# A change to a kernel

A Trainium2 kernel in Tile. Each change is traced through the code before it is run; then its result is given, and at the end why.

## The inputs

From the reference program:

~~~python
D_MODEL = 1024
BATCH = 1
SEQ = 1024
DEPTH = 1
DEC_BATCH = 8
DEC_SEQ = 1
PAST_LEN = 8192
PAGE_SIZE = 128
D_SSD = D_MODEL
SSD_HEADDIM = 64
H_SSD = D_SSD // SSD_HEADDIM
SSD_GROUPS = 2
SSD_STATE = 128
CONV_K = 4
CONV_DIM = D_SSD + 2 * SSD_GROUPS * SSD_STATE
SSD_CHUNK = 128
D_RWKV = D_MODEL
HD_RWKV = 64
H_RWKV = D_RWKV // HD_RWKV
W_RANK = 64
A_RANK = 64
G_RANK = 128
RWKV_PROJ = 3 * D_RWKV + W_RANK + A_RANK + G_RANK
RWKV_LN_EPS = 64e-5
D_IN = D_SSD + CONV_DIM + H_SSD + RWKV_PROJ + 2 * D_MODEL
N_MEM = 256
MEM_HEADS = 4
MEM_HD = D_MODEL // MEM_HEADS
N_KEYS = 128
N_EXPERTS = N_KEYS * N_KEYS
PEER_HEADS = 8
PEER_DKEY = 256
PEER_HALF = PEER_DKEY // 2
PEER_TOPK = 16
PEER_BLOCK = 128
NORM_EPS = 1e-6
kernel_name = 'hybrid_ssd_rwkv7_peer_decode_step'
~~~

The reference program's inputs, by name, type and shape:

~~~text
x_prompt: float32 [1, 1024, 1024]
x_sample: float32 [8, 1, 1024]
mem_prompt: float32 [1, 256, 1024]
state_ssm: float32 [1, 8, 16, 64, 128]
state_conv: float32 [1, 8, 3, 1536]
state_wkv: float32 [1, 8, 16, 64, 64]
state_shift: float32 [1, 8, 3328]
cache_mem_k: float32 [1, 8, 256, 4, 256]
cache_mem_v: float32 [1, 8, 256, 4, 256]
norm_mix_w: float32 [1, 1024]
w_in: float32 [1, 1024, 7952]
conv_w: float32 [1, 4, 1536]
conv_b: float32 [1, 1536]
dt_bias: float32 [1, 16]
a_log: float32 [1, 16]
d_skip: float32 [1, 16]
ssd_norm_w: float32 [1, 1024]
rwkv_mu: float32 [1, 3328]
rwkv_w0: float32 [1, 1024]
rwkv_w2: float32 [1, 64, 1024]
rwkv_a0: float32 [1, 1024]
rwkv_a2: float32 [1, 64, 1024]
rwkv_g2: float32 [1, 128, 1024]
rwkv_k_k: float32 [1, 1024]
rwkv_k_a: float32 [1, 1024]
rwkv_r_k: float32 [1, 16, 64]
rwkv_ln_w: float32 [1, 1024]
rwkv_ln_b: float32 [1, 1024]
w_out: float32 [1, 1024, 1024]
norm_mem_w: float32 [1, 1024]
mem_norm_w: float32 [1, 1024]
w_mk: float32 [1, 1024, 1024]
w_mv: float32 [1, 1024, 1024]
w_mq: float32 [1, 1024, 1024]
w_mo: float32 [1, 1024, 1024]
norm_ffn_w: float32 [1, 1024]
w_pq: float32 [1, 1024, 2048]
sub_keys: float32 [1, 8, 2, 128, 128]
expert_u: float32 [1, 16384, 1024]
expert_v: float32 [1, 16384, 1024]
norm_final_w: float32 [1024]
~~~

## The kernel

This version passes the check below. Parts that the changes do not touch are left out, as marked.

~~~python
import math
from contextlib import ExitStack
import concourse.bass as bass
from concourse import mybir
from concourse._compat import with_exitstack
F32 = mybir.dt.float32
F32R = mybir.dt.float32r
I32 = mybir.dt.int32
U32 = mybir.dt.uint32
BF = mybir.dt.bfloat16
AF = mybir.ActivationFunctionType
OP = mybir.AluOpType
AX = mybir.AxisListType
P = 128
D = 1024
NS = 8
GROUPS = ((0, 2), (2, 2), (4, 2), (6, 2))
TMAX = 256
Z0, XBC0, DT0, RW0, GS0, GR0 = 0, 1024, 2560, 2576, 5904, 6928
EC = math.exp(-0.5)
NCAND = 50
ROWS = ((0, 1, 16), (1, 1, 8), (2, 1, 5), (3, 1, 4), (4, 1, 3), (5, 3, 2), (8, 8, 1))
NQ3, NG4, NXA, NK1, NU, NUT, NVS, NW, NAC = 26, 6, 2, 5, 7, 9, 6, 5, 1
NQ3B, NSC = 5, 3
ORDER = 0
SATT = (0, 3)
MPOS = 2
SPLIT = (0,)
LATE_SLOTS = ((), tuple(range(64, 128)))
LEAD = 3
ACT_A = range(0, 32, 2)
SPLIT_V = 3
PB = 16
GATHERED = ((0, 1), (0,), ())
def ap4(a, offset, dims):
    return bass.AP(tensor=a.tensor, offset=a.offset + offset, ap=dims)
@with_exitstack
def decode_layer(ctx, tc, I, O):
    nc = tc.nc
    kept = ctx.enter_context(tc.tile_pool(name="kept", bufs=1))
    we = ctx.enter_context(tc.tile_pool(name="we", bufs=1))
    fronts = ctx.enter_context(ExitStack())
    rows_of = fronts.enter_context(tc.tile_pool(name="rows_of", bufs=1))
    const = fronts.enter_context(tc.tile_pool(name="const", bufs=1))
    wk = fronts.enter_context(tc.tile_pool(name="wk", bufs=1))
    psp = ctx.enter_context(tc.tile_pool(name="psp", bufs=1, space=bass.MemoryType.PSUM))
    dr = ctx.enter_context(tc.tile_pool(name="dr", bufs=1, space=bass.MemoryType.DRAM))
    V, S, G, T = nc.vector, nc.scalar, nc.gpsimd, nc.tensor
    load = nc.sync.dma_start
    uid = [0]
    of_experts = {"xa", "acc", "ssm", "act", "cf", "idx", "gate", "dg", "dgs", "six", "sgt", "sact", "ssf"}
    pools = {tag: rows_of for tag in ("U", "q3b", "sc", "gsum")}
    def t(tag, shape, bufs, dt=F32):
        uid[0] += 1
        return (we if tag in of_experts else pools.get(tag, pools.get("wd", wk))).tile(shape, dt, tag=tag, name=f"{tag}_{uid[0]}", bufs=bufs)
    def n_u():
        return NUT if "wd" in pools else NU
    def rowt():
        return t("U", [P, D], n_u())
    def q3():
        return t("q3", [P, 2, TMAX], NQ3)
    def q3b():
        return t("q3b", [P, 2, TMAX], NQ3B)
    def qw():
        return t("qw", [P, 2, TMAX + NS], 4)
    def g4():
        return t("g4", [P, D], NG4)
    def k1():
        return t("k1", [P, 256], NK1)
    def f2():
        return t("f2", [P, 512], 4)
    def pst(tag, bufs):
        uid[0] += 1
        return psp.tile([P, 512], F32, tag=tag, name=f"{tag}_{uid[0]}", bufs=bufs)
    def pp():
        return pst("pp", 2)
    def tp():
        return pst("tp", 1)
    def pg():
        return pst("pg", 1)
    def pc():
        return pst("pc", 2)
    def pv():
        uid[0] += 1
        return psp.tile([P, D], F32, tag="pv", name=f"pv_{uid[0]}", bufs=1)
    def mm(out, a, b, first=True, last=True):
        T.matmul(out, a, b, start=first, stop=last)
    def copy(out, in_, scale=None, bias=None):
        if bias is not None:
            S.activation(out, in_, AF.Identity, scale=scale if scale is not None else 1.0, bias=bias)
        else:
            S.activation(out, in_, AF.Copy, scale=scale if scale is not None else 1.0)
    def gtt(out, a, b, op):
        G.tensor_tensor(out, a, b, op=op)
    ident = kept.tile([P, P], F32, name="ident")
# ... lines 96 to 98 left out
    ones = kept.tile([P, P], F32, name="ones")
    G.memset(ones, 1.0)
    triu = const.tile([P, P], F32, name="triu")
    G.affine_select(out=triu, in_=ones, compare_op=OP.is_ge, fill=0.0, base=0,
                    pattern=[[1, P]], channel_multiplier=-1)
    maskg = const.tile([P, 2, 64], F32, name="maskg")
# ... lines 105 to 110 left out
    rmask = const.tile([P, TMAX // 64, 64], F32, name="rmask")
    G.memset(rmask, 1.0)
    G.memset(rmask[:, :, 0:1], 0.0)
    sel4 = const.tile([P, 2, 32], F32, name="sel4")
# ... lines 115 to 118 left out
    sel4t = const.tile([P, 2, P], F32, name="sel4t")
# ... lines 120 to 124 left out
    blk8 = kept.tile([P, NS], F32, name="blk8")
# ... lines 126 to 129 left out
    iota = kept.tile([P, P], F32, name="iota")
    G.iota(iota, pattern=[[1, P]], base=0, channel_multiplier=0, allow_small_or_imprecise_dtypes=True)
    niota = kept.tile([P, P], F32, name="niota")
    copy(niota, iota, scale=-1.0)
    iota50 = iota[:, :NCAND]
    eps = kept.tile([P, 4], F32, name="eps")
    for i, e in enumerate((1e-6, 16e-6, 64e-5, 0.0)):
        G.memset(eps[:, i:i + 1], e)
    halfc = const.tile([P, 1], F32, name="halfc")
    G.memset(halfc, -0.5 * EC)
    rows = g4()
    at, spots = 0, {}
# ... lines 142 to 151 left out
    cols = const.tile([P, at + at2], F32, name="cols")
# ... lines 153 to 157 left out
    def col(name, i, n=1):
        return cols[:, spots[name] + i:spots[name] + i + n]
# ... lines 160 to 165 left out
    ka1 = const.tile([P, 8], F32, name="ka1")
    V.tensor_scalar(ka1, col("rwkv_k_a", 0, 8), -1.0, 1.0, op0=OP.mult, op1=OP.add)
    omu = const.tile([P, 26], F32, name="omu")
    V.tensor_scalar(omu, col("rwkv_mu", 0, 26), -1.0, 1.0, op0=OP.mult, op1=OP.add)
    def rowb(dst, name, off, n, parts=P):
        load(dst, ap4(I[name], off, [[0, parts], [1, n]]))
    dtb = const.tile([P, 16], F32, name="dtb")
    rowb(dtb, "dt_bias", 0, 16)
    alog = const.tile([P, 16], F32, name="alog")
# ... lines 175 to 177 left out
    dsk = const.tile([P, 16], F32, name="dsk")
    rowb(dsk, "d_skip", 0, 16)
    finw = kept.tile([8, P], F32, name="finw")
    load(finw, ap4(I["norm_final_w"], 0, [[P, 8], [1, P]]))
    wdt = const.tile([P, 8, 16], F32, name="wdt")
    w_in = I["w_in"][0]
    load(wdt, w_in[:, DT0:DT0 + 16].rearrange("(k p) c -> p k c", p=P))
    st = const.tile([P, D], F32, name="st")
    G.memset(st, 0.0)
    rst = const.tile([P, 8, 64], F32, name="rst")
    G.memset(rst, 0.0)
    TT = [const.tile([P, 8, 64], F32, name=f"TT_{i}") for i in range(2)]
# ... lines 190 to 192 left out
    halo = const.tile([P, 12, 3], F32, name="halo")
    G.memset(halo, 0.0)
    shl = const.tile([P, 26], F32, name="shl")
    G.memset(shl, 0.0)
    x2_d = dr.tile([SEQ_ALL, D], F32, name="x2_d")
    xb_d = dr.tile([SEQ_ALL, D], F32, name="xb_d")
    kt_d = dr.tile([2, P, 4, 256], F32, name="kt_d")
    v_d = dr.tile([2, P, D], F32, name="v_d")
    nd_d = [dr.tile([TMAX // 2, 32, 32], F32, name=f"nd_{i}") for i in range(2)]
    td_d = [dr.tile([TMAX // 2, 32, 32], F32, name=f"td_{i}") for i in range(2)]
    def rstd(ss, n, w, scale, e):
        S.activation(ss[:n, :w], ss[:n, :w], AF.Sqrt, scale=scale, bias=eps[:n, e:e + 1])
        V.reciprocal(ss[:n, :w], ss[:n, :w])
    def sumsq(x, n, ss, j=None):
        j = f2().bitcast(BF) if j is None else j
        S.activation(j[:n, :], x, AF.Square, accum_out=ss)
    def weights(w, c0, n=256, split=False):
        x = Weights()
        for i in range(2):
            load(x.half[i][:, :, :n], w[i * 512:(i + 1) * 512, c0:c0 + n].rearrange("(k p) c -> p k c", p=P))
        return parts(x) if split else x
    def wtile(dt=F32):
        return t("w", [P, 4, 256], NW, dt)
    class Weights:
        def __init__(self):
            self.half = [wtile() for _ in range(2)]
        def of(self, k, s):
            return self.half[k // 4][:, k % 4, s]
    class Parts:
        def __init__(self, n):
            self.hi = [t("qw", [P, 2, TMAX + NS], 4, F32R) for _ in range(4)]
            self.lo = [t(tag, [P, D], bufs, F32R)[:, :3 * n].rearrange("p (k x) -> p k x", k=3)
                       for tag, bufs in (("U", n_u()), ("U", n_u()), ("xa", NXA))]
        def of(self, k, s):
            return self.hi[k // 2][:, k % 2, s], self.lo[k // 3][:, k % 3, s]
    def parts(wt):
        def row():
            return t("U", [P, D], n_u(), F32R).rearrange("p (k x) -> p k x", k=4)
        hi, lo = [], []
        for i, w in enumerate(wt.half):
            hi.append(row())
            copy(hi[i], w)
            lo.append(row() if i else wtile(F32R))
            V.tensor_tensor(lo[i], w, hi[i].bitcast(F32), op=OP.subtract)
        return [tuple(x[k // 4][:, k % 4, :] for x in (hi, lo)) for k in range(8)]
    def three(out, a, b, first, last):
        for i, (x, y) in enumerate(((a[0], b[0]), (a[0], b[1]), (a[1], b[0]))):
            mm(out, x, y, first and i == 0, last and i == 2)
    def to_cols(x, n, dst, t0, wname=None):
        for hf in range(2):
# ... lines 243 to 262 left out
    def by_channel(wt, j, h, n, p):
        for k in range(8):
            if isinstance(h, Parts):
                three(p[:, :n], [x[:, j * P:(j + 1) * P] for x in wt[k]], h.of(k, slice(0, n)), k == 0, k == 7)
            else:
                mm(p[:, :n], wt.of(k, slice(j * P, (j + 1) * P)), h[k // 2][:, k % 2, :n], k == 0, k == 7)
    def by_token(wt, h, t0, n, p, nw=256):
        for k in range(8):
            if isinstance(h, Parts):
                three(p[:n, :nw], h.of(k, slice(t0, t0 + n)), wt[k], k == 0, k == 7)
            else:
                mm(p[:n, :nw], h[k // 2][:, k % 2, t0:t0 + n], wt.of(k, slice(0, nw)), k == 0, k == 7)
    kt2_d = dr.tile([2, P, 8, P], F32, name="kt2_d")
    def memory():
        def cols4(dst, x, b):
            p = pv()
            for c in range(8):
                T.transpose(p[:, c * P:(c + 1) * P], x[:, c * P:(c + 1) * P], ident)
            for c in range(8):
                copy(dst[c // 4][:, c % 4, b * P:(b + 1) * P], p[:, c * P:(c + 1) * P], scale=col("mem_norm_w", c))
        def weights4(name, c0):
            w = [t("xa", [P, D], NXA).rearrange("p (k c) -> p k c", k=4) for _ in range(2)]
            for i in range(2):
                load(w[i], I[name][0, i * 512:(i + 1) * 512, c0:c0 + 256].rearrange("(k p) c -> p k c", p=P))
            return w
        mt = [rowt().rearrange("p (k x) -> p k x", k=4) for _ in range(2)]
        ss = t("ssm", [P, 2], 1)
        for b in range(2):
            x = rowt()
            load(x, I["mem_prompt"][0, b * P:(b + 1) * P, :])
            j = t("acc", [P, D], NAC)
            S.activation(j, x, AF.Square, accum_out=ss[:, b:b + 1])
            rstd(ss[:, b:b + 1], P, 1, 1.0 / D, 0)
            copy(x, x, scale=ss[:, b:b + 1])
            cols4(mt, x, b)
        kt = [rowt().rearrange("p (c m) -> p c m", c=4) for _ in range(2)]
        for i in range(4):
            w = weights4("w_mk", i * 256)
            p = pv()
            for j in range(2):
                for k in range(8):
                    mm(p[:, j * 512:j * 512 + 256], w[k // 4][:, k % 4, j * P:(j + 1) * P], mt[k // 4][:, k % 4, :],
                       k == 0, k == 7)
            copy(kt[i // 2][:, (i % 2) * 2:(i % 2) * 2 + 2, :], p.rearrange("p (j x) -> p j x", j=2)[:, :, 0:256])
        for i in range(2):
            load(kt_d[i], kt[i])
        for b in range(2):
            k = t("acc", [P, D], NAC)
            p = pv()
            for c in range(8):
                T.transpose(p[:, c * P:(c + 1) * P], kt[c // 4][:, c % 4, b * P:(b + 1) * P], ident)
            copy(k, p)
            load(O["mem_k_prompt"][0, 0, b * P:(b + 1) * P].rearrange("m h d -> m (h d)"), k)
        vt = [rowt() for _ in range(2)]
        for i in range(4):
            w = weights4("w_mv", i * 256)
            p = pv()
            for b in range(2):
                for k in range(8):
                    mm(p[:, b * 512:b * 512 + 256], mt[k // 4][:, k % 4, b * P:(b + 1) * P], w[k // 4][:, k % 4, :],
                       k == 0, k == 7)
            for b in range(2):
                copy(vt[b][:, i * 256:(i + 1) * 256], p[:, b * 512:b * 512 + 256])
        for b in range(2):
            load(v_d[b], vt[b])
            load(O["mem_v_prompt"][0, 0, b * P:(b + 1) * P].rearrange("m h d -> m (h d)"), vt[b])
    smp = {"raw": const.tile([P, 38, NS], F32, name="sraw"), "dt": const.tile([NS, 2, 16], F32, name="sdt"),
           "gl": const.tile([P, NS], F32, name="sgl"),
           "q": const.tile([P, 8, NS], F32, name="sqT"), "o": const.tile([P, 8, NS], F32, name="soT"),
           "sc": dr.tile([NS, 8, 256], F32, name="sc_d"), "x1": dr.tile([NS, D], F32, name="x1_d"),
           "ys": dr.tile([NS, D], F32, name="ys_d"), "yr": dr.tile([NS, D], F32, name="yr_d")}
    class Best:
        def __init__(self, n, nh):
            self.n, self.nh = n, nh
            x = q3b().rearrange("p j x -> p (j x)")
            self.s, self.i, self.f = (x[:, i * P:i * P + nh * 32].rearrange("p (h c k) -> p h c k", h=nh, c=2)
                                      for i in range(3))
            self.i = self.i.bitcast(U32)
            self.tops, self.posu = (x[:, 384 + i * 64:384 + i * 64 + nh * 16].rearrange("p (h k) -> p h k", h=nh)
                                    for i in range(2))
            self.posu = self.posu.bitcast(U32)
            self.posf, self.idf = (x[:, P + i * 64:P + i * 64 + nh * 16].rearrange("p (h k) -> p h k", h=nh)
                                   for i in range(2))
        def top16(self, x, v, i):
            V.max(v[:, 0:8], x)
            V.max_index(i[:, 0:8], v[:, 0:8], x)
            V.match_replace(x, v[:, 0:8], x, -3.0e38)
            V.max(v[:, 8:16], x)
            V.max_index(i[:, 8:16], v[:, 8:16], x)
        def add(self, sc, h):
            for j in range(2):
                self.top16(sc[:self.n, j * P:(j + 1) * P], self.s[:self.n, h, j, :], self.i[:self.n, h, j, :])
# ... lines 355 to 384 left out
    def front(gi):
        b0, nb = GROUPS[gi]
        sa, sm, sc_ = gi == 0, gi == 1, gi == 2
        TP = nb * P
        TT_ = TP + (NS if sa else 0)
        last = gi == len(GROUPS) - 1
        nch = TP // 64
        blocks = [(b * P, P) for b in range(nb)] + ([(TP, NS)] if sa or sm else [])
        body = blocks[:nb] if sa else blocks
        mg = [g4() for _ in blocks]
        def src_x(i):
            return I["x_prompt"][0, (b0 + i) * P:(b0 + i + 1) * P, :] if i < nb else I["x_sample"][:, 0, :]
        ss = t("ss", [P, 4], 4)
        for i, (t0, n) in enumerate(blocks):
# ... lines 399 to 404 left out
        for i, (t0, n) in enumerate(blocks):
# ... lines 406 to 410 left out
        def aside_satt(n):
            for _ in range(n if sc_ else 0):
                next(satt)
# ... lines 414 to 430 left out
        for b, (t0, n) in enumerate(blocks if sa else blocks[:nb]):
            for k in range(8):
                xs = [x.bitcast(F32) for x in hT.of(k, slice(t0, t0 + n))] if sa else [hT[k // 2][:, k % 2, t0:t0 + n]]
                for i, x in enumerate(xs):
                    mm(p[:n, b * 16:b * 16 + 16], x, wdt[:, k, :], k == 0 and i == 0, k == 7 and i == len(xs) - 1)
        def softplus(n, s):
            m = s.stop - s.start
# ... lines 438 to 477 left out
                def cw(k):
                    return col("conv_w", k * 12 + ct)
# ... lines 480 to 490 left out
        aside_satt(17)
        if last:
            p = tp()
            T.transpose(p[:36, :P], halo.rearrange("p c i -> p (c i)"), ident)
# ... lines 495 to 498 left out
        def ch(ct, t0, n):
            return xb[ct // 2][:, ct % 2, t0:t0 + n]
# ... lines 501 to 518 left out
            def hb(a, n=8):
                return a.unsqueeze(2).to_broadcast([P, n, 64])
            def h3(a):
                return a.rearrange("p (h c) -> p h c", c=64)
# ... lines 523 to 574 left out
        for b in range(nb):
            for g in range(2):
                s5 = slice(g * 512, g * 512 + 512)
                V.scalar_tensor_tensor(mg[b][:, s5], mg[b][:, s5], ssq[:, b:b + 1], ssdw[g], op0=OP.mult, op1=OP.mult)
        if last:
            for i in range(2):
                p = tp()
# ... lines 582 to 595 left out
        def mix(wt, ct0, dst):
            for j in range(2):
                ct = ct0 + j
                p = pp()
                by_channel(wt, j, hT, TT_, p)
                copy(dst[:, j, :TP], p[:, :TP], scale=omu[:, ct:ct + 1])
                if sa:
                    copy(smp["raw"][:, 12 + ct, :], p[:, TP:TT_])
                copy(shl[:, ct:ct + 1], p[:, TP - 1:TP])
                V.scalar_tensor_tensor(dst[:, j, 1:TP], p[:, 0:TP - 1], col("rwkv_mu", ct), dst[:, j, 1:TP],
                                       op0=OP.mult, op1=OP.add)
            V.tensor_tensor(dst[:, :, 0], dst[:, :, 0], sm_[:, ct0:ct0 + 2], op=OP.add)
# ... lines 608 to 613 left out
        npart = nch * 32
        ndg, tdg = nd_d[gi % 2], td_d[gi % 2]
        vq = [[q3b().rearrange("p j x -> p (j x)") for _ in range(2)] for _ in range(nb)]
        bo = t("bo", [P, 2, 16], 2)
        wc = t("wc", [P, 8, TMAX // 64], 2)
        LT, BK = [], []
        def c4(x):
            return x[:, :, :TP].rearrange("p j (c x) -> p j c x", x=64)
# ... lines 622 to 705 left out
                        l, bk = LT[2 * q + j], BK[2 * q + j]
                        for s in range(2):
                            sl = slice(s * 64, s * 64 + 64)
                            x = (c * 2 + j) * 64
                            mm(p[sl, x:x + 64], l[sl, 2 * b + c, 0:64], bk[sl, 2 * b + c, 64 - 64 * s:128 - 64 * s])
                nt = f2()
                copy(nt[:, :256], p[:, :256])
                n3 = nt[:, :256].rearrange("p (c j i) -> p c j i", c=2, j=2)
                for c in range(2):
                    for s in range(2):
                        for hf in range(2):
                            r0 = hf * nch * 16 + (2 * b + c) * 16 + s * 8 + 2 * q
                            r = s * 64 + hf * 32
                            load(ndg[r0:r0 + 2].rearrange("j t i -> t j i"), n3[r:r + 32, c, :, hf * 32:hf * 32 + 32])
        sn = g4().rearrange("p (a c) -> p a c", a=32)
        sf = g4()
        stt = sf.rearrange("p (a c) -> p a c", a=32)
        tmp = f2()
        load(sn[:npart], ndg[:npart])
        G.memset(sf[:npart], 0.0)
        G.memset(sf[:npart, ::33], 1.0)
        for i in range(31):
            m = 31 - i
            x = tmp[:npart, :m * (i + 1)].rearrange("p (a c) -> p a c", a=m)
            V.tensor_tensor(x, sn[:npart, i + 1:, i:i + 1].to_broadcast([npart, m, i + 1]),
                            stt[:npart, i:i + 1, 0:i + 1].to_broadcast([npart, m, i + 1]), op=OP.mult)
            V.tensor_tensor(stt[:npart, i + 1:, 0:i + 1], stt[:npart, i + 1:, 0:i + 1], x, op=OP.add)
        load(tdg[:npart], stt[:npart])
        for i in range(4):
            wt = weights(w_in, GS0 + i * 256, split=sa)
            s2 = slice(i * 256, i * 256 + 256)
            for b, (t0, n) in enumerate(body):
                p = pp()
                by_token(wt, hT, t0, n, p)
                th = f2()
                S.activation(th[:n, :256], p[:n, :256], AF.Tanh, scale=0.5)
                V.scalar_tensor_tensor(mg[b][:n, s2], th[:n, :256], 1.0, mg[b][:n, s2], op0=OP.add, op1=OP.mult)
        gg = [[q3().rearrange("p j x -> p (j x)") for _ in range(2)] for _ in range(nb)]
        for q in range(4):
            qs = slice(q * 256, q * 256 + 256)
            g2 = k1()
            load(g2, I["rwkv_g2"][0, :, qs])
            wt = weights(w_in, GR0 + q * 256, split=sa)
            for b, (t0, n) in enumerate(body):
                p = pp()
                by_token(wt, hT, t0, n, p)
                th = f2()
                S.activation(th[:n, :256], p[:n, :256], AF.Tanh, scale=0.5)
                p2 = pc()
                if b < nb:
                    mm(p2[:, :256], lor[:, 1, t0:t0 + n], g2)
                    V.scalar_tensor_tensor(gg[b][q // 2][:, (q % 2) * 256:(q % 2) * 256 + 256], th[:, :256], 1.0,
                                           p2[:, :256], op0=OP.add, op1=OP.mult)
                else:
                    mm(p2[:n, :256], smp["gl"], g2)
                    V.scalar_tensor_tensor(th[:n, :256], th[:n, :256], 1.0, p2[:n, :256], op0=OP.add, op1=OP.mult)
                    gy = f2()
                    load(gy[:n, :256], smp["yr"][:, qs])
                    V.tensor_tensor(gy[:n, :256], th[:n, :256], gy[:n, :256], op=OP.mult)
                    V.tensor_tensor(mg[nb][:n, qs], mg[nb][:n, qs], gy[:n, :256], op=OP.add)
        if gi == 0 and MPOS == 0:
            memory()
            keys()
        lnw = []
        for hh in range(2):
            x = g4()
            rowb(x[:, 0:512], "rwkv_ln_w", hh * 512, 512)
            rowb(x[:, 512:1024], "rwkv_ln_b", hh * 512, 512)
            lnw.append(x)
        def scan(b):
            yq = [q3().rearrange("p j x -> p (j x)") for _ in range(2)]
            for c in range(2):
                ch_ = 2 * b + c
                cr = slice(c * 64, c * 64 + 64)
                sls = [slice(s * 64, s * 64 + 64) for s in range(2)]
                tx = t("tx", [64, D], 1)
                tw = f2()
                t32 = tx[0:32, 0:D].rearrange("p (f s a j) -> p f s a j", f=2, s=2, a=8)
                tr = tx[32:64, 0:D].rearrange("p (f s a j) -> p f s a j", f=2, s=2, a=8)
                n21 = tw[0:32].rearrange("p (s a j) -> p s a j", s=2, a=8)
                wsb = tw[32:64].rearrange("p (s a j) -> p s a j", s=2, a=8)
                for hf in range(2):
                    r0 = hf * nch * 16 + ch_ * 16
                    load(t32[:, hf].rearrange("p s a j -> p (s a) j"), tdg[r0:r0 + 16].rearrange("x t j -> t x j"))
                V.transpose(tx[32:64, 0:D], tx[0:32, 0:D])
                tt = TT[ch_ % 2]
                for s in range(2):
                    copy(tt[s * 64:s * 64 + 32, :, 0:32], tr[:, 0, s])
                    copy(tt[s * 64 + 32:s * 64 + 64, :, 32:64], tr[:, 1, s])
                km = f2().rearrange("p (a x) -> p a x", a=8)
                E = [[q3().rearrange("p j (a x) -> p (j a) x", x=P) for _ in range(2)] for _ in range(2)]
                for g in range(2):
                    g4_ = slice(4 * g, 4 * g + 4)
                    for s, sl in enumerate(sls):
                        p = (pg, pc)[s]()
                        for a in range(4):
                            mm(p[:, a * P:(a + 1) * P], BK[4 * g + a][sl, ch_, :], LT[4 * g + a][sl, ch_, :])
                        p4 = p.rearrange("p (a m x) -> p a m x", a=4, m=2)
                        b_ = 64 - 64 * s
                        copy(n21[:, s, g4_], p4[b_:b_ + 32, :, 0, 32:64])
                        V.tensor_tensor(E[s][g][:, :, 64:128], p4[:, :, 1, :],
                                        maskg[:, 1, None, :].to_broadcast([P, 4, 64]), op=OP.mult)
                        V.tensor_tensor(km[sl, g4_, :], p4[sl, :, 0, :],
                                        maskg[sl, 0, None, :].to_broadcast([64, 4, 64]), op=OP.mult)
                    p = tp()
                    for a in range(4):
                        T.transpose(p[:, a * P:(a + 1) * P], BK[4 * g + a][:, ch_, :], ident)
                    p4 = p.rearrange("p (a s x) -> p a s x", a=4, s=2)
                    for s in range(2):
                        copy(E[s][g][:, :, 0:64], p4[:, :, s, :])
                p = tp()
                for s in range(2):
                    for a in range(8):
                        x = (s * 8 + a) * 32
                        mm(p[0:32, x:x + 32], n21[:, s, a, :], t32[:, 0, s, a, :])
                copy(wsb, p[0:32, :].rearrange("p (s a j) -> p s a j", s=2, a=8))
                p = tp()
                for s in range(2):
                    for a in range(8):
                        mm(p[s * 64:s * 64 + 32, a * 32:a * 32 + 32], wsb[:, s, a, :], tr[:, 1, s, a, :])
                for s in range(2):
                    sl = slice(s * 64, s * 64 + 32)
                    copy(tt[sl, :, 32:64], p[sl, :256].rearrange("p (a j) -> p a j", a=8))
                uv = g4().rearrange("p (s x) -> p s x", s=2)
                def by_parity(x):
                    return x.rearrange("p (a s v) -> p s a v", s=2, v=64)
# ... lines 832 to 879 left out
            for hh in range(2):
# ... lines 881 to 891 left out
                V.tensor_tensor(mg[b][:, hh * 512:hh * 512 + 512], mg[b][:, hh * 512:hh * 512 + 512], y, op=OP.add)
        def final_states():
            for i in range(2):
                p = tp()
                for j in range(4):
                    T.transpose(p[0:64, j * P:(j + 1) * P], rst[:, 4 * i + j, :], ident)
                o = f2()
                copy(o[0:64, :], p[0:64, :])
                load(O["wkv_prompt"][0, 0, 8 * i:8 * i + 8].rearrange("h v k -> v h k"),
                     o[0:64, :].rearrange("p (h k) -> p h k", h=8))
            p = tp()
            T.transpose(p[:26, :P], shl, ident)
            o = f2()
            copy(o[:26, :P], p[:26, :P])
            load(ap4(O["shift_prompt"], 0, [[P, 26], [1, P]]), o[:26, :P])
        def rest(bl):
            nl = len(bl)
            TP = nl * P
            TT_ = TP + (NS if sm else 0)
            mg_ = [mg[b] for b in bl] + mg[nb:]
            body = [(i * P, P) for i in range(nl)] + ([(TP, NS)] if sm else [])
            def project(w, src, smp_src=None):
                for i in range(4):
                    wt = weights(w, i * 256)
                    s2 = slice(i * 256, i * 256 + 256)
                    for b, (t0, n) in enumerate(body):
                        p = pp()
                        if b == nl and smp_src:
                            by_token(wt, smp_src, 0, n, p)
                        else:
                            by_token(wt, src, t0, n, p)
                        V.tensor_tensor(mg_[b][:n, s2], p[:n, :256], mg_[b][:n, s2], op=OP.add)
            mT = [qw() for _ in range(4)]
            for b, (t0, n) in enumerate(body):
                to_cols(mg_[b][:n, :], n, mT, t0)
            for b, (t0, n) in enumerate(body):
                load(mg_[b][:n, :], src_x(bl[b] if b < nl else nb))
            project(I["w_out"][0], mT)
            def norm(scale_cb):
                ss = t("ss", [P, 4], 4)
                for i, (t0, n) in enumerate(body):
                    sumsq(mg_[i][:n, :], n, ss[:n, i:i + 1])
                rstd(ss, P, nl, 1.0 / D, 0)
                if len(body) > nl:
                    rstd(ss[:, nl:], NS, 1, 1.0 / D, 0)
                for i, (t0, n) in enumerate(body):
                    scale_cb(i, t0, n, ss[:n, i:i + 1])
            h2 = [qw() for _ in range(4)]
            def mem_norm(i, t0, n, r):
                x = g4()
                copy(x[:n, :], mg_[i][:n, :], scale=r)
                to_cols(x[:n, :], n, h2, t0, "norm_mem_w")
            norm(mem_norm)
            qT = [q3() for _ in range(4)]
            for i in range(4):
                wt = weights(I["w_mq"][0], i * 256)
                for j in range(2):
                    p = pp()
                    by_channel(wt, j, h2, TT_, p)
                    copy(qT[i][:, j, :TP], p[:, :TP])
                    if sm:
                        copy(smp["q"][:, 2 * i + j, :], p[:, TP:TT_])
            if sm:
                load(smp["x1"], mg_[nl][:NS, :])
                body = body[:nl]
            if sc_:
                body = body + [(TP, NS)]
                mg_.append(g4())
                load(mg_[nl][:NS, :], smp["x1"])
            TT_ = TP + (NS if sc_ else 0)
            nbs = len(body)
            if gi == 0 and bl[0] == 0 and MPOS == 3:
                memory()
                keys()
            kt = [q3() for _ in range(4)]
            vt = [[q3().rearrange("p j x -> p (j x)") for _ in range(2)] for _ in range(2)]
            for i in range(2):
                for j in range(2):
                    load(kt[2 * i + j], kt_d[i, :, 2 * j:2 * j + 2, :])
                    load(vt[i][j], v_d[i, :, j * 512:j * 512 + 512])
            oT = [qw() for _ in range(4)]
            for b in range(nl):
                t0 = b * P
                pr = [q3() for _ in range(2)]
                sx = t("sx", [P, 2, 4], 2)
                for hp in range(2):
                    p = pg()
                    for h2_ in range(2):
                        h = hp * 2 + h2_
                        for k in range(2):
                            c = 2 * h + k
                            mm(p[:, h2_ * 256:h2_ * 256 + 256], qT[h][:, k, t0:t0 + P], kt[c // 2][:, c % 2, :],
                               k == 0, k == 1)
                    p3 = p.rearrange("p (h m) -> p h m", h=2)
                    nm = sx[:, 0, hp * 2:hp * 2 + 2]
                    V.tensor_reduce(nm, p3, axis=AX.X, op=OP.max)
                    V.tensor_scalar(nm, nm, -1.0 / 16, None, op0=OP.mult)
                    for h2_ in range(2):
                        h = hp * 2 + h2_
                        S.activation(pr[hp][:, h2_, :], p3[:, h2_, :], AF.Exp, scale=1.0 / 16, bias=sx[:, 0, h:h + 1],
                                     accum_out=sx[:, 1, h:h + 1])
                V.reciprocal(sx[:, 1, :], sx[:, 1, :])
                for hp in range(2):
                    V.tensor_tensor(pr[hp], pr[hp], sx[:, 1, 2 * hp:2 * hp + 2].unsqueeze(2).to_broadcast([P, 2, 256]),
                                    op=OP.mult)
                prT = [q3().rearrange("p j (a x) -> p (j a) x", x=P) for _ in range(2)]
                for i in range(2):
                    p = tp()
                    for j in range(4):
                        x = i * 4 + j
                        T.transpose(p[:, j * P:(j + 1) * P], pr[x // 4][:, x // 2 % 2, (x % 2) * P:(x % 2) * P + P], ident)
                    copy(prT[i], p.rearrange("p (x t) -> p x t", x=4))
                for i in range(2):
                    p = pp()
                    for j in range(4):
                        d = i * 4 + j
                        for k in range(2):
                            mm(p[:, j * P:(j + 1) * P], vt[k][d // 4][:, d % 4 * P:d % 4 * P + P], prT[d // 4][:, (d // 2) % 2 * 2 + k, :],
                               k == 0, k == 1)
                    p4 = p.rearrange("p (a j t) -> p a j t", a=2, j=2)
                    for a in range(2):
                        copy(oT[i * 2 + a][:, :, t0:t0 + P], p4[:, a])
            project(I["w_mo"][0], oT, [smp["o"][:, 2 * i:2 * i + 2, :] for i in range(4)])
            r0 = b0 * P
            xbT = [qw() if sc_ else q3() for _ in range(4)]
            row0 = [(b0 + b) * P for b in bl] + ([SEQ_ALL - NS] if sc_ else [])
            ffnw = g4()
            rowb(ffnw, "norm_ffn_w", 0, D)
            def ffn_norm(i, t0, n, r):
                load(x2_d[row0[i]:row0[i] + n, :], mg_[i][:n, :])
                x = g4()
                V.scalar_tensor_tensor(x[:n, :], mg_[i][:n, :], r, ffnw[:n, :], op0=OP.mult, op1=OP.mult)
                load(xb_d[row0[i]:row0[i] + n, :], x[:n, :])
                to_cols(x[:n, :], n, xbT, t0)
            norm(ffn_norm)
            kT = [q3().rearrange("p j (a x) -> p (j a) x", x=P) for _ in range(4)]
            for i in range(4):
                load(kT[i], kt2_d[i // 2, :, i % 2 * 4:i % 2 * 4 + 4, :])
            got = [(t("idx", [P, 8, 16], 5, I32), t("gate", [P, 8, 16], 4)) for _ in bl]
            for h in range(8):
                if h % 4 == 0:
                    best = [Best(P, 4) for _ in bl]
                wt = weights(I["w_pq"][0], h * 256)
                qh = q3()
                for j in range(2):
                    p = pp()
                    by_channel(wt, j, xbT, TT_, p)
                    copy(qh[:, j, :TP], p[:, :TP])
                    if sc_:
                        qs8 = t("qs8", [P, 2, NS], 2) if j == 0 else qs8
                        copy(qs8[:, j, :], p[:, TP:TT_])
                for b, (t0, n) in enumerate(body):
                    p = pc()
                    for j in range(2):
                        x = h * 2 + j
                        mm(p[:n, j * P:(j + 1) * P], qh[:, j, t0:t0 + n] if b < nl else qs8[:, j, :],
                           kT[x // 4][:, x % 4, :])
                    sc = t("sc", [P, 256], NSC)
                    copy(sc[:n, :], p[:n, :256])
                    if b < nl:
                        best[b].add(sc, h % 4)
                    else:
                        load(smp["sc"][:, h, :], sc[:n, :])
                if h % 4 == 3:
                    hs = slice(h - 3, h + 1)
                    for b in range(nl):
                        best[b].pairs(got[b][0][:, hs], got[b][1][:, hs])
            res = [(row0[b], P) + got[b] for b in range(nl)]
            if sc_:
                res.append((row0[nl], NS) + sample_choice())
            return res
        if gi in SPLIT and ORDER:
            res = []
            for b in range(nb):
                scan(b)
                if gi == 0 and b == 0 and MPOS:
                    memory()
                    keys()
                res += rest([b])
        else:
            for b in range(nb):
                scan(b)
                if gi == 0 and b + 1 == MPOS:
                    memory()
                    keys()
            if last and ORDER == 0:
                final_states()
            res = [x for b in range(nb) for x in rest([b])] if gi in SPLIT else rest(list(range(nb)))
        if last and ORDER:
            final_states()
        return res
    def b8(x, off, n):
        return ap4(x, off, [[0, NS], [n, 16], [1, n]])
    def sample_recurrences():
        def xa():
            return t("acc", [P, D], NAC)
        def sp():
            return pv()[:, 0:512]
        def bc(x):
            return x.unsqueeze(2).to_broadcast([P, x.shape[1], NS])
        raw = smp["raw"]
        A, B = (t("xa", [P, D], NXA) for _ in range(2))
        vec = A[:, 0:384].rearrange("p (c v b) -> p c v b", c=8, v=6)
        xc8 = A[:, 384:480].rearrange("p (c b) -> p c b", b=NS)
        tmp = A[:, 480:688].rearrange("p (c b) -> p c b", b=NS)
        rws = A[:, 688:896].rearrange("p (c b) -> p c b", b=NS)
        lo = A[:, 896:912].rearrange("p (c b) -> p c b", b=NS)
        hs = B[:, 0:288].rearrange("p (b i c) -> p c i b", i=3, c=12)
        shs = B[:, 288:496].rearrange("p (b c) -> p c b", c=26)
        w1 = B[:, 496:560].rearrange("p (c b) -> p c b", b=NS)
        w2 = B[:, 560:624].rearrange("p (c b) -> p c b", b=NS)
        w3 = B[:, 624:688]
        r = xa()
        src = I["state_conv"][0].rearrange("b i (c k) -> (b i c) k", k=P)
        for i in range(3):
            load(r[:96, i * P:(i + 1) * P], src[i * 96:(i + 1) * 96, :])
        src = I["state_shift"][0].rearrange("b (c k) -> (b c) k", k=P)
        for i in range(2):
            load(r[:104, (3 + i) * P:(4 + i) * P], src[i * 104:(i + 1) * 104, :])
        p = sp()
        for i in range(3):
            T.transpose(p[:, i * 96:(i + 1) * 96], r[:96, i * P:(i + 1) * P], ident[:96, :96])
        for i in range(2):
            T.transpose(p[:, 288 + i * 104:288 + (i + 1) * 104], r[:104, (3 + i) * P:(4 + i) * P], ident[:104, :104])
        copy(B[:, 0:496], p[:, 0:496])
        acc, th = tmp[:, 0:12], tmp[:, 12:24]
        V.tensor_tensor(acc, raw[:, 0:12], bc(col("conv_w", 36, 12)), op=OP.mult)
        V.tensor_tensor(acc, acc, bc(col("conv_b", 0, 12)), op=OP.add)
        for k in range(3):
            V.tensor_tensor(th, hs[:, :, k, :], bc(col("conv_w", k * 12, 12)), op=OP.mult)
            V.tensor_tensor(acc, acc, th, op=OP.add)
        S.activation(th, acc, AF.Tanh)
        V.scalar_tensor_tensor(xc8, th, 1.0, acc, op0=OP.add, op1=OP.mult)
        sx = dr.tile([NS, 1536], F32, name="sx_d")
        sd = dr.tile([2, NS, 16], F32, name="sd_d")
        sy = smp["ys"]
        for c0 in (0, 4, 8):
            p = sp()
            for j in range(4):
                T.matmul(p[:NS, j * P:(j + 1) * P], xc8[:, c0 + j, :], ident, start=True, stop=True)
            o = xa()
            copy(o[:NS, 0:512], p[:NS, :])
            load(sx[:, c0 * P:(c0 + 4) * P], o[:NS, 0:512])
        sdt = smp["dt"]
        load(sd[0], sdt[:, 0, :])
        S.activation(sdt[:, 1, :], sdt[:, 1, :], AF.Exp)
        load(sd[1], sdt[:, 1, :])
        pk = rowt()
        x = pk[:, 0:64]
        load(x, sx[:, 0:D].rearrange("b (h p) -> b h p", p=64))
# ... lines 1142 to 1208 left out
        sr = dr.tile([6, NS, D], F32, name="sr_d")
# ... lines 1210 to 1233 left out
            def kb(x):
                return x[:, None, :].to_broadcast([P, 16, 64])
            def vb(x):
                return x.unsqueeze(2).to_broadcast([P, 16, 64])
# ... lines 1238 to 1278 left out
    def sample_attention():
# ... lines 1280 to 1285 left out
        def rows(name, b):
            x = [wtile().rearrange("p a b -> p (a b)") for _ in range(2)]
            for m in range(2):
                load(x[m], I[name][0, b, m * P:(m + 1) * P].rearrange("p h d -> p (h d)"))
            return x
# ... lines 1291 to 1320 left out
        for b in range(NS):
            x = rows("cache_mem_v", b)
            for m in range(2):
                for i in range(2):
                    mm(po[i][:40, :], prm[m][:, b, i, :], x[m][:, i * 512:i * 512 + 512], b == 0 and m == 0,
                       b == NS - 1 and m == 1)
            yield
        so = qs
# ... lines 1329 to 1334 left out
        copy(smp["o"], p[:, :64].rearrange("p (d b) -> p d b", d=8))
        while True:
            yield
    U_tab, V_tab = I["expert_u"][0], I["expert_v"][0]
    def gather(dst, table, idx):
        G.indirect_dma_start(out=dst, out_offset=None, in_=table,
                             in_offset=bass.IndirectOffsetOnAxis(ap=idx, axis=0))
    def dot(u, x, out):
        V.tensor_tensor_reduce(out=u, in0=u, in1=x, scale=1.0, scalar=0.0, op0=OP.mult, op1=OP.add, accum_out=out)
    def finish(y, n, dst):
        tail = "wd" in pools
        ss = t("ssf", [P, 1], 2)
        sumsq(y[:n, :], n, ss[:n, :], t("xa", [P, D], NXA) if tail else rowt())
        rstd(ss, n, 1, 1.0 / D, 0)
        if tail:
            p = [tp(), pg()]
        else:
            p = pv()
            p = [p[:, 0:512], p[:, 512:1024]]
        for i in range(8):
            mm(p[i // 4][:, i % 4 * P:(i % 4 + 1) * P], ident[:8, i:i + 1].to_broadcast([8, P]), finw)
        for i in range(2):
            s = slice(i * 512, (i + 1) * 512)
            V.scalar_tensor_tensor(y[:n, s], y[:n, s], ss[:n, 0:1], p[i][:n, :], op0=OP.mult, op1=OP.mult)
        load(dst, y[:n, :])
    def start(choice):
        r0, n, idx, gate = choice
        x = t("xa", [P, D], NXA)
        load(x, xb_d[r0:r0 + P, :])
        return dict(x=x, act=t("act", [P, P], 2), cf=t("cf", [P, P], 5), r0=r0, idx=idx,
                    ix=idx.rearrange("p h k -> p (h k)"), gt=gate.rearrange("p h k -> p (h k)"))
    def u_step(z, k):
        u = rowt()
        gather(u, U_tab, z["ix"][:, k:k + 1])
        dot(u, z["x"], z["act"][:, k:k + 1])
        if k % PB == PB - 1:
            s = slice(k - PB + 1, k + 1)
            S.activation(z["cf"][:, s], z["act"][:, s], AF.Gelu)
            V.tensor_tensor(z["cf"][:, s], z["cf"][:, s], z["gt"][:, s], op=OP.mult)
    def v_step(z, k, slots=()):
        if k == 0:
            if slots:
                z["pv"] = pv()
            z["acc"] = t("acc", [P, D], NAC)
            load(z["acc"], x2_d[z["r0"]:z["r0"] + P, :])
        v = rowt()
        gather(v, V_tab, z["ix"][:, k:k + 1])
        cf = z["cf"][:, k:k + 1]
        if k in slots:
            dg = t("dg", [P, P], 2)
            copy(dg, ident, scale=cf)
            for hf in range(2):
                s = slice(hf * 512, (hf + 1) * 512)
                mm(z["pv"][:, s], dg, v[:, s], k == slots[0], k == slots[-1])
        else:
            V.scalar_tensor_tensor(z["acc"], v, cf, z["acc"], op0=OP.mult, op1=OP.add)
        if k == P - 1:
            if slots:
                V.tensor_tensor(z["acc"], z["pv"], z["acc"], op=OP.add)
            finish(z["acc"], P, O["y_prompt"][0, z["r0"]:z["r0"] + P, :])
    def experts(chosen, v=()):
        state = []
        steps = [(i, k) for i in range(len(chosen)) for k in range(P)]
        for n in range(len(steps) + PB):
            if n < len(steps):
                i, k = steps[n]
                if k == 0:
                    state.append(start(chosen[i]))
                u_step(state[i], k)
            if n >= PB and steps[n - PB][0] in v:
                i, k = steps[n - PB]
                v_step(state[i], k)
        return state
    def spread(cmat, blocks):
        for b, z in blocks:
            parts, ii = (t("vs", [P, 512], NVS) for _ in range(2))
            parts = parts[:, 0:384].rearrange("p (i k) -> p i k", i=3)
            ix = z["idx"].rearrange("p h k -> p (h k)")
            hi, lo = (ii[:, i * P:(i + 1) * P].bitcast(I32) for i in range(2))
            V.tensor_scalar(hi, ix, 7, None, op0=OP.arith_shift_right)
            V.tensor_scalar(lo, ix, P - 1, None, op0=OP.bitwise_and)
            V.tensor_copy(parts[:, 0, :], lo)
            V.tensor_copy(parts[:, 1, :], hi)
            p = tp()
            for i, x in enumerate((parts[:, 0, :], parts[:, 1, :], z["cf"])):
                T.transpose(p[:, i * P:(i + 1) * P], x, ident)
            by = t("by", [P, 3, P], 2)
            copy(by[:, 0, :], p[:, 0:P], scale=-1.0)
            copy(by[:, 1:3, :], p[:, P:384].rearrange("p (i x) -> p i x", i=2))
            for t0 in range(0, P, 4):
                ra, rb = (t("vs", [P, 512], NVS).rearrange("p (a x) -> p a x", a=4) for _ in range(2))
                if t0 // 4 in ACT_A:
                    for a in range(4):
                        S.activation(ra[:, a, :], iota, AF.Abs, bias=by[:, 0, t0 + a:t0 + a + 1])
                    S.activation(ra, ra, AF.Relu, scale=-1.0, bias=ones[:, 0:1])
                else:
                    V.tensor_tensor(ra, niota[:, None, :].to_broadcast([P, 4, P]),
                                    by[:, 0, t0:t0 + 4].unsqueeze(2).to_broadcast([P, 4, P]), op=OP.is_equal)
                for a in range(4):
                    V.tensor_scalar(rb[:, a, :], iota, by[:, 1, t0 + a:t0 + a + 1], by[:, 2, t0 + a:t0 + a + 1],
                                    op0=OP.is_equal, op1=OP.mult)
                p = tp() if t0 // 4 % 2 else pg()
                for a in range(4):
                    mm(p[:, a * P:(a + 1) * P], ra[:, a, :], rb[:, a, :])
                copy(cmat[:, :, b * P + t0:b * P + t0 + 4], p.rearrange("p (a x) -> p x a", a=4))
    def dense_sum(blocks, cmat):
        nt = len(blocks) * P
        acc = []
        for b in range(len(blocks)):
            acc.append((pc(), pc()) if b % 2 == 0 else (pp(), pp()))
        for c in range(P):
            v = rowt()
            load(v, V_tab[c * P:(c + 1) * P, :])
            if c % SPLIT_V == 0:
                for hf in range(2):
                    for b in range(len(blocks)):
                        mm(acc[b][hf], cmat[:, c, b * P:(b + 1) * P], v[:, hf * 512:(hf + 1) * 512], c == 0, c == P - 1)
                yield
                continue
            ch, cl = (t("cs", [P, 2 * P], 4, F32R) for _ in range(2))
            copy(ch[:, :nt], cmat[:, c, :nt])
            V.tensor_tensor(cl[:, :nt], cmat[:, c, :nt], ch[:, :nt].bitcast(F32), op=OP.subtract)
            for hf in range(2):
                s = slice(hf * 512, (hf + 1) * 512)
                vh, vl = (t("vs", [P, 512], NVS, F32R) for _ in range(2))
                copy(vh, v[:, s])
                V.tensor_tensor(vl, v[:, s], vh.bitcast(F32), op=OP.subtract)
                for b in range(len(blocks)):
                    bs = slice(b * P, (b + 1) * P)
                    for i, (x, y) in enumerate(((ch, vh), (ch, vl), (cl, vh))):
                        mm(acc[b][hf], x[:, bs], y, c == 0 and i == 0, c == P - 1 and i == 2)
            yield
        ys = []
        for b, z in enumerate(blocks):
            y = rowt()
            load(y, x2_d[z["r0"]:z["r0"] + P, :])
            for hf in range(2):
                s = slice(hf * 512, (hf + 1) * 512)
                V.tensor_tensor(y[:, s], acc[b][hf], y[:, s], op=OP.add)
            ys.append(y)
        for z, y in zip(blocks, ys):
            finish(y, P, O["y_prompt"][0, z["r0"]:z["r0"] + P, :])
    def sample_choice():
        sc = k1()
        load(sc[:64, :], smp["sc"].rearrange("t h x -> (t h) x"))
        best = Best(64, 1)
        best.add(sc, 0)
        f = k1()
        pi, pf = f[:64, 0:16].bitcast(I32), f[:64, 16:32]
        best.pairs(pi[:, None, :], pf[:, None, :])
        ix = t("six", [P, 8], 1, I32)
        gt = t("sgt", [P, 8], 1)
        for x, y, dt in ((pi, ix, I32), (pf, gt, F32)):
            d = dr.tile([64, 16], dt, name=f"sch_{dt.name if hasattr(dt, 'name') else dt}")
            load(d, x)
            load(y, d.rearrange("p (a k) -> (p a) k", a=2))
        return ix, gt
    def sample_experts(r0, n, ix, gt):
# ... lines 1493 to 1512 left out
        finish(y, NS, O["y_sample"][:, 0, :])
    def keys():
        for i in range(2):
            x = rowt()
            load(x.rearrange("p (x d) -> p x d", x=8),
                 I["sub_keys"][0].rearrange("h c k d -> k (h c) d")[:, i * 8:i * 8 + 8, :])
            p = pv()
            for c in range(8):
                T.transpose(p[:, c * P:(c + 1) * P], x[:, c * P:(c + 1) * P], ident)
            o = t("acc", [P, D], NAC)
            copy(o, p)
            load(kt2_d[i], o.rearrange("p (x k) -> p x k", x=8))
    def prompts(chosen):
        return [c for c in chosen if c[1] == P]
    def samples(chosen):
        for c in chosen:
            if c[1] < P:
                sample_experts(*c)
    late = []
    chosen = front(0)
    sample_recurrences()
    for gi in range(1, len(GROUPS)):
        ahead = front(gi)
        z = experts(prompts(chosen), GATHERED[gi - 1])
        late += [x for i, x in enumerate(z) if i not in GATHERED[gi - 1]]
        samples(chosen)
        chosen = ahead
    for slots in LATE_SLOTS:
        z = late.pop(0)
        for k in range(P):
            v_step(z, k, slots)
    fronts.close()
    rows_late = ctx.enter_context(tc.tile_pool(name="rows_late", bufs=1, reuse_waits="tile"))
    for tag in ("U", "cs", "by"):
        pools[tag] = rows_late
    pools["wd"] = ctx.enter_context(tc.tile_pool(name="wd", bufs=1, reuse_waits="tile"))
    cmat = t("cmat", [P, P, 2 * P], 1)
    chosen = prompts(chosen)
    z = start(chosen[0])
    for k in range(P):
        u_step(z, k)
    late.append(z)
    z = start(chosen[1])
    late.append(z)
    dense = late[:2]
# ... lines 1558 to 1560 left out
    for n in range(P // PB + LEAD):
        for k in range(n * PB, n * PB + PB):
            if k < P:
                steps.append((u_step, k))
            if n >= LEAD:
                steps.append((v_step, k - LEAD * PB))
    for step, k in steps[:LEAD * PB]:
        step(late[-1], k)
    steps = steps[LEAD * PB:]
    at = 0
# ... lines 1571 to 1574 left out
SEQ_ALL = 1024 + NS
_INS = ['x_prompt', 'x_sample', 'mem_prompt', 'state_ssm', 'state_conv', 'state_wkv', 'state_shift', 'cache_mem_k',
# ... lines 1577 to 1580 left out
_OUTS = [('y_prompt', (1, 1024, 1024)), ('y_sample', (8, 1, 1024)), ('ssm_prompt', (1, 1, 16, 64, 128)),
# ... lines 1582 to 1585 left out
def kernel(**inputs):
# ... lines 1587 to 1592 left out
    for name in _INS:
        a = _np.ascontiguousarray(inputs[name])
        arrays[f"in_{name}_dram"] = a
        ins[name] = nc.dram_tensor(f"in_{name}_dram", a.shape, mybir.dt.from_np(a.dtype), kind="ExternalInput").ap()
    for i, (name, shape) in enumerate(_OUTS):
        outs[name] = nc.dram_tensor(f"out_{i}_dram", shape, F32, kind="ExternalOutput").ap()
    with _tile.TileContext(nc, schedule_with_timeline_sim=True) as tc:
        decode_layer(tc, ins, outs)
    r = _run(nc, [arrays], core_ids=[0])
    return tuple(r.results[0][f"out_{i}_dram"] for i in range(len(_OUTS)))
~~~

## The check

Each version is built for the chip and then run in the instruction-level simulator with its race detector on. The run must end, and the outputs must be finite and agree with the reference within bounds. A version can fail by a data race, a semaphore race, a deadlock, NaN or inf, wrong values, a read of memory that it has not written, or a refusal by the build. The simulator fills memory that was never written with NaN and refuses most reads of bytes that still belong to an earlier tile. Tile gives a tile its slot at its first write; tiles of one tag take their slots in the order in which the code first writes them, while other ready work may be reordered; a deadlock over slots is found when the kernel is built.

## Change 1, to the kernel above

~~~diff
--- before.py
+++ after.py
@@ -22,10 +22,8 @@
 ROWS = ((0, 1, 16), (1, 1, 8), (2, 1, 5), (3, 1, 4), (4, 1, 3), (5, 3, 2), (8, 8, 1))
 NQ3, NG4, NXA, NK1, NU, NUT, NVS, NW, NAC = 26, 6, 2, 5, 7, 9, 6, 5, 1
 NQ3B, NSC = 5, 3
-ORDER = 0
 SATT = (0, 3)
-MPOS = 2
-SPLIT = (0,)
+SERIAL = (0,)
 LATE_SLOTS = ((), tuple(range(64, 128)))
 LEAD = 3
 ACT_A = range(0, 32, 2)
@@ -763,9 +761,6 @@
                     load(gy[:n, :256], smp["yr"][:, qs])
                     V.tensor_tensor(gy[:n, :256], th[:n, :256], gy[:n, :256], op=OP.mult)
                     V.tensor_tensor(mg[nb][:n, qs], mg[nb][:n, qs], gy[:n, :256], op=OP.add)
-        if gi == 0 and MPOS == 0:
-            memory()
-            keys()
         lnw = []
         for hh in range(2):
             x = g4()
@@ -960,9 +955,6 @@
                 load(mg_[nl][:NS, :], smp["x1"])
             TT_ = TP + (NS if sc_ else 0)
             nbs = len(body)
-            if gi == 0 and bl[0] == 0 and MPOS == 3:
-                memory()
-                keys()
             kt = [q3() for _ in range(4)]
             vt = [[q3().rearrange("p j x -> p (j x)") for _ in range(2)] for _ in range(2)]
             for i in range(2):
@@ -1060,25 +1052,20 @@
             if sc_:
                 res.append((row0[nl], NS) + sample_choice())
             return res
-        if gi in SPLIT and ORDER:
+        if gi in SERIAL:
             res = []
             for b in range(nb):
                 scan(b)
-                if gi == 0 and b == 0 and MPOS:
+                if gi == 0 and b == 0:
                     memory()
                     keys()
                 res += rest([b])
         else:
             for b in range(nb):
                 scan(b)
-                if gi == 0 and b + 1 == MPOS:
-                    memory()
-                    keys()
-            if last and ORDER == 0:
+            if last:
                 final_states()
-            res = [x for b in range(nb) for x in rest([b])] if gi in SPLIT else rest(list(range(nb)))
-        if last and ORDER:
-            final_states()
+            res = rest(list(range(nb)))
         return res
     def b8(x, off, n):
         return ap4(x, off, [[0, NS], [n, 16], [1, n]])
~~~

### Trace

1. Diff, hunk by hunk.
 - Constants: `ORDER = 0`, `MPOS = 2` and `SPLIT = (0,)` go; `SERIAL = (0,)` comes.
 - Front, before `lnw`: the `MPOS == 0` call of `memory()`/`keys()` goes.
 - `rest`, before `kt`: the `MPOS == 3` call goes.
 - End of `front`: for gi 0 the branch now runs scan(0), memory, keys, rest([0]), scan(1), rest([1]). For gi 1..3 it runs the scans, `final_states()` when last, then `rest(list(range(nb)))`. Tags touched by the move include q3, q3b, g4, qw, f2, U, xa, acc, w; PSUM pv, pg, pp, pc, tp.

2. Names. The removed constants were `ORDER`, `MPOS`, `SPLIT`. Their printed uses are all in the removed hunks. The two removed memory calls were dead, since MPOS was 2. For gi 1..3 the old code also took the else branch, and `gi in SPLIT` was false there, so it called `rest(list(range(nb)))` too. Those groups are unchanged.

3. Old order for gi 0: ORDER was 0, so scan(0), scan(1), memory and keys (b + 1 == 2), then rest([0]), rest([1]). The new order puts all of rest([0]) before scan(1). Everything scan(1) still reads must stay resident through rest([0]).

4. Does rest([0]) read what memory() and keys() write? `kt_d`, `v_d` and `kt2_d` are written in them, before rest([0]) in both orders. Tile tracks the DRAM tiles. That closes.

5. State carried from scan(0) to scan(1): `rst`, `TT[ch_ % 2]`, `tdg`. The printed part of rest writes none of them; `tdg` is `td_d[0]` and the next front takes `td_d[1]`. The values are unaffected. The middle of scan is left out.

6. Tag g4, six slots. Held for scan(1): `mg[1]` and `lnw[0]`, `lnw[1]`. rest([0]) holds `mg[0]`. `mg[2]`, the sample block in gi 0, is not in `body` for `sa`, so its printed use ends before the gates. In rest([0]), `ffnw = g4()` stays live while `x = g4()` is written. The count is mg 2 + lnw 2 + ffnw 1 + x 1 = 6, exactly `NG4`. It fits with no slack. After ffn_norm, mg[0], ffnw and x are free for scan(1)'s `uv`.

7. Tag q3b, five slots. `vq[1]` keeps two; `Best(P, 4)` takes one at h = 0 and one at h = 4. Four at most in the printed lines. It fits.

8. Tag qw, four slots. hT's hi parts were last read by the `by_token` of the GR0 gates, before scan(0). `mT`, `h2` and `oT` follow one another, as before. U: memory's rows need mt 2, kt 2, vt 2 plus a passing row, which is 7 at most, and scan's printed code takes no U. That fits too.

9. Tag q3, 26 slots of 2 KiB. gg is printed as `q3()`: four tiles for nb = 2. scan takes `yq` 2 and `E` 4. LT and BK are eight each (index 2q+j, 4g+a), each indexed [P, 4 chunks, 128], or 2 KiB per tile. Their allocation lies in lines left out. With q3: 16 + 4 + 2 + 4 = 26, exactly `NQ3`.

10. Could LT/BK have another tag? Rough space, KiB per partition: q3 52, g4 24, U 28, w 20, qw 8.3, q3b 10, f2 8, xa 8, acc 4, k1 5, sc 3, tx 4 give about 174. st, rst, TT add 10, and the 512-byte constants, cols, cf, act, maskg, rmask, sel4t and the rest around 12 or more. That is about 196 of the roughly 208 usable that the Trainium skill's SBUF page gives. A separate 32 KiB does not fit, and the other printed tags lack the count (U has seven rows). So LT/BK are in q3, an inference but a tight one.

11. q3 during rest([0]). scan(1) reads `BK[4 * g + a][sl, ch_, :]` and `LT[...]` for ch_ = 2, 3, so all 16 stay live. `gg[1]`, printed as filled before the scans, belongs to block 1, and its consumer is in scan's omitted tail; two more slots. Held: 18. Free: 26 - 18 = 8.

12. Demand in rest([0]), in first-write order: qT 4, then kt0, vt00, kt1, vt01, kt2, vt10, kt3, vt11, then pr0, pr1, prT0, prT1. Live together on the face of it is 12 before pr. Question: can early releases stretch eight slots?
 - qT takes 4; kt0, vt00, kt1, vt01 take 4. All eight are used.
 - With nl = 1, `c // 2` equals h, so scores for h = 0 read only qT[0] and kt[0], h = 1 only qT[1] and kt[1]. Both need only `pg()`. Those four slots can be released.
 - kt2, vt10, kt3, vt11 take them. Held now: vt 4, qT[2], qT[3], kt2, kt3. Eight again.
 - pr[0] is first written by the `AF.Exp` of hp = 0 and needs a ninth slot.

13. Who can free it? The vt tiles are read only by the product with `prT`, which needs pr. qT[2], kt2, qT[3], kt3 are read by the hp = 1 scores, written into a new `pg()`. That tag has bufs 1, and its slot is held by hp = 0's scores until the Exp into pr[0] reads them. So Exp waits for a q3 slot, the slot waits for the hp = 1 scores, and these wait for pg, which waits for Exp. The only other releases are of LT, BK, gg[1] by scan(1).

14. Can scan(1) run first? Its `yq` and `E` are q3 tiles first written after rest([0])'s in code order, and slots of one tag are handed out in that order. They cannot overtake pr[0]. The cycle closes. In the old order LT, BK and gg were all released before rest([0]), leaving 26 free for a peak near 16.

15. Rest([1]) and later groups see the old occupancy. No data race, unwritten read or operand problem came up; g4 is full but fits.

16. Weighing: the q3 cycle does not depend on schedule, given LT/BK in q3, which step 10 supports by space and step 9 by the exact 26. The forecast is that slot allocation finds a deadlock at build. What could overturn it is a shorter holding of LT/BK in the omitted lines, which the printed scan reads contradict.

Verdict before the run: it deadlocks (chance of passing: 7 in 100).

### Result

The version deadlocked.

~~~text
DeadlockException: Deadlock detected!
Tile tx_851_5361 (needed by I-5363, InstDMACopy from kernel.py::784) is waiting for a slot of tag 'tx' of pool 'wk' (bufs=1); all of that tag's slots are held by tx_830_5149.
Tile w_729_4605 (needed by I-4607, InstDMACopy from kernel.py::210) is waiting for a slot of tag 'w' of pool 'wk' (bufs=5); all of that tag's slots are held by w_722_4576, w_723_4577, w_725_4590, w_726_4591, w_728_4604.
Tile q3_711_4516 (needed by I-4526, InstActivation from kernel.py::983) is waiting for a slot of tag 'q3' of pool 'wk' (bufs=26); all of that tag's slots are held by q3_320_2051, q3_321_2052, q3_322_2060, q3_323_2061, q3_363_2306, q3_364_2307, q3_365_2315, q3_366_2316, q3_406_2561, q3_407_2562, q3_408_2570, q3_409_2571, q3_449_2816, q3_450_2817, q3_451_2825, q3_452_2826, q3_502_3215, q3_503_3216, q3_681_4398, q3_682_4399, q3_701_4498, q3_702_4499, q3_703_4500, q3_704_4501, q3_705_4502, q3_706_4503.
Tile pg_715_4528 (needed by I-4529, InstMatmult from kernel.py::85) is waiting for a slot of tag 'pg' of pool 'psp' (bufs=1); all of that tag's slots are held by pg_714_4519.
Tile pv_2429_13966 (needed by I-13967, InstMatmult from kernel.py::85) is waiting for a slot of tag 'pv' of pool 'psp' (bufs=1); all of that tag's slots are held by pv_2185_12733.
If the tiles on a line above must be live at the same time, raise bufs= for their tag or give some of them another tag.
  line 1586, in kernel: with _tile.TileContext(nc, schedule_with_timeline_sim=True) as tc:
~~~

## Trying a fix

Steps 11 to 13 found it: `q3_711` is `pr[0]`, `pg_715` the hp = 1 scores. Behind it, `xbT` and `kT` fill the eight free slots before `qh`. Both `pr` and `qh` need slots outside q3; q3b has three spare of the same shape.

~~~diff
--- before.py
+++ after.py
@@ -965,5 +965,5 @@
             for b in range(nl):
                 t0 = b * P
-                pr = [q3() for _ in range(2)]
+                pr = [q3b() for _ in range(2)]
                 sx = t("sx", [P, 2, 4], 2)
                 for hp in range(2):
@@ -1025,5 +1025,5 @@
                     best = [Best(P, 4) for _ in bl]
                 wt = weights(I["w_pq"][0], h * 256)
-                qh = q3()
+                qh = q3b()
                 for j in range(2):
                     p = pp()
~~~

The Exp no longer waits for q3, so pg and four q3 slots come free for `prT`. Later `xbT` and `kT` fill exactly eight. In q3b, `vq[1]` likely holds two; `pr` adds two, then `Best` and `qh` share three slots. No space is added. The exact g4 count and temporaries in the left-out `pairs` and scan remain the risk, a moderate one. Chance of passing: 82 in 100.

The patched version passed the check.

The run confirms that the two lines together let the build and the check finish; neither was tested alone, and it was not run on a chip. The patch cures the fault for the check and keeps the changed order. In all groups, `pr` and `qh` now share the five q3b slots with `vq` and `Best`. That q3b has "three spare" rests on left-out reads of `vq[0]`.

## Why change 1 failed

The rule comes from Tile's slot order: a tag's slots go out in the order of first writes, so a later stage that must itself first write tiles of that tag, as `scan(1)` must its `yq` and `E`, cannot overtake an earlier one that waits on the tag, and what only its work past that point releases stays held. Before the change both scans stood ahead of either `rest`, so what `scan(1)` reads was released before the attention of `rest([0])` asked for q3. The count of tiles moved to q3b has to cover each phase of `rest([0])`, not the attention alone.

On a chip. The build stops while the instructions are being ordered, so no program exists and nothing reaches a chip.

The trace in hindsight. The forecast was right, and steps 11 to 14 decided it. Step 10 placed `LT`/`BK` in q3 by a space estimate, because their allocation is left out; the sixteen early q3 holders bear it out. The trace stopped at the attention and did not name the later shortage at `qh`, which follows from the printed calls; no run showed it alone. Steps 5, 7 and 8 leaned on unprinted parts of `scan`. The patched version passed with `g4` left at six slots, so the exact fit of step 6 was enough for the check.

To carry over. When a stage is moved ahead of another that still reads long-lived tiles, count the free slots of their shared tag against the moved stage's first writes in code order, through its last phase. Then check whether each release it needs sits behind a write that itself waits for a slot, of the same tag or of another such as the one-slot PSUM tag `pg`.
